# A change to a kernel

A Trainium2 kernel in Tile. Each change is traced through the code before it is run; then its result is given, and at the end why.

## The inputs

From the reference program:

~~~python
D_MODEL = 1024
BATCH = 1
SEQ = 512
DEPTH = 2
POOL_GROUPS = 4
POOL_GROUP_DIM = D_MODEL // 16
POOL_WIDTH = POOL_GROUPS * POOL_GROUP_DIM
POOL_WINDOWS = (2, 4, 8, 16)
MLA_HEADS = 8
MLA_NOPE_DIM = D_MODEL // 16
MLA_ROPE_DIM = D_MODEL // 32
MLA_V_DIM = D_MODEL // 16
MLA_Q_RANK = 3 * D_MODEL // 8
MLA_KV_RANK = D_MODEL // 4
MLA_QK_DIM = MLA_NOPE_DIM + MLA_ROPE_DIM
MLA_WIDTH = MLA_HEADS * MLA_V_DIM
ROPE_THETA = 10000.0
Q_BLOCK = 128
LRU_WIDTH = D_MODEL // 4
LRU_HEADS = 4
LRU_HEAD_DIM = LRU_WIDTH // LRU_HEADS
CONV_WIDTH = 4
LRU_C = 8.0
N_BRANCH = 3
D_FF = 4 * D_MODEL
EPS = 1e-6
IN_POOL_END = POOL_WIDTH
IN_Q_END = IN_POOL_END + MLA_Q_RANK
IN_KV_END = IN_Q_END + MLA_KV_RANK + MLA_ROPE_DIM
IN_LRU_END = IN_KV_END + LRU_WIDTH
IN_COLS = IN_LRU_END + N_BRANCH * D_MODEL
HEAD_DIM = 128
BLOCK = 128
GRID_W = 64
NEG_INF = -1e30
RET_HEADS = D_MODEL // 256
RET_DK = 128
RET_DV = 256
RET_CHUNK = 128
RET_THETA = 10000.0
SWA_HEADS = D_MODEL // HEAD_DIM
def setup_inputs(seed=0):
    out = dict(first_inputs(seed))
    for name, value in second_inputs(seed + 1).items():
        if name != "x":
            out[name + "_2"] = value
    return out
def setup_inputs(seed=0):
    import zlib
    import numpy as np
    out = dict(_drawn_inputs(seed))
    spreads = {}
    factors = {'g_q': 8.0,
     'g_kv': 4.527,
     'b_lru_a': 8.0,
     'b_lru_x': 8.0,
     'b_gate': 8.0,
     'ret_norm_2': 2.884,
     'swa_q_norm_2': 8.0,
     'swa_k_norm_2': 8.0,
     'swa_sink_2': 8.0,
     'ax_q_norm_2': 8.0,
     'ax_k_norm_2': 8.0}
    for name, (base, spread) in spreads.items():
        noise = np.random.default_rng([zlib.crc32(name.encode()), seed]).standard_normal(out[name].shape)
        drawn = base * np.exp(spread * noise) if base else spread * noise
        out[name] = __import__('jax').numpy.asarray(drawn.astype(out[name].dtype))
    for name, factor in factors.items():
        out[name] = (out[name] * factor).astype(out[name].dtype)
    return out
~~~

## The kernel

This version passes the check below. Parts that the changes do not touch are left out, as marked.

~~~python
import contextlib
import math
import numpy as np
import concourse.bass as bass
import concourse.tile as tile
from concourse import mybir
F32 = mybir.dt.float32
F32R = mybir.dt.float32r
I32 = mybir.dt.int32
AF = mybir.ActivationFunctionType
ALU = mybir.AluOpType
AX = mybir.AxisListType
S = 512
D = 1024
P = 128
KD = D // P
FF = 4 * D
KF = FF // P
NB = S // P
EPS = 1e-6
NEG = -1e30
HM = 8
QK = 96
QR = 384
KVR = 256
ROPE = 32
POOL0, QL0, KV0, KR0, LRU0, GATE0 = 0, 256, 640, 896, 928, 1184
RH = 4
SWH = 8
GW = 64
AHEAD = 3
NP = 8
def _rng(a, n=P):
    return tuple(range(a, a + n))
def _gemm(name, l, cols, k0=0, nk=KD):
    return [(name, l, _rng((k0 + k) * P), tuple(cols)) for k in range(nk)]
def _pairs(cols):
    return tuple(tuple(cols[i:i + P]) for i in range(0, len(cols), P))
def slab_ckv(l, i):
    return _gemm("w_in", l, _rng(KV0 + P * i))
def slab_kr(l):
    kr = list(range(KR0, KR0 + 32))
    sw = kr[16:] + kr[:16]
    return _gemm("w_in", l, kr + sw + kr + sw)
def slab_in(l, c0):
    return _gemm("w_in", l, _rng(c0))
def q_cols(h):
    nope = list(range(h * QK, h * QK + 64))
    rp = list(range(h * QK + 64, h * QK + 96))
    sw = rp[16:] + rp[:16]
    return nope + rp + sw if h % 2 == 0 else rp + sw + nope
def slab_qup(l, n):
    out = []
    for t in range(8 * n, 8 * n + 8):
        h, k = divmod(t, 3)
        out.append(("w_q_up", l, _rng(k * P), tuple(q_cols(h))))
    return out
def slab_kn(l):
    out = []
    for j in range(HM // 2):
        cols = _rng(2 * j * P, 64) + _rng((2 * j + 1) * P, 64)
        for k in range(2):
            out.append(("w_kv_up", l, _rng(k * P), cols))
    return out
def slab_v(l):
    out = []
    for k in range(2):
        for j in range(4):
            cols = _rng(2 * j * P + 64, 64) + _rng((2 * j + 1) * P + 64, 64)
            out.append(("w_kv_up", l, _rng(k * P), cols))
    return out
def slab_diag(l):
    out = []
    for name in ("w_pool_grp", "w_lru_a", "w_lru_x"):
        for c in range(2):
            out.append((name, (l, 2 * c), "diag", None))
    return out + [None, None]
def slab_cat_a(l, n):
    out = []
    for d in (2 * n, 2 * n + 1):
        for k in range(2):
            out.append(("w_pool_proj", l, _rng(k * P), _rng(d * P)))
        for k in range(2):
            out.append(("w_lru_proj", l, _rng(k * P), _rng(d * P)))
    return out
def slab_cat_b(l, n):
    return [("w_mla_o", l, _rng(k * P), _rng(d * P)) for d in (2 * n, 2 * n + 1) for k in range(4)]
def slab_tok(name, l, c0, half):
    out = []
    for k in range(4 * half, 4 * half + 4):
        for j in range(2):
            out.append((name, l, _rng(k * P), _rng(c0 + j * P)))
    return out
def slab_out(name, l, k0, n):
    return [(name, l, _rng((k0 + k) * P), _rng(d * P)) for d in (2 * n, 2 * n + 1) for k in range(4)]
def ax_cols(c0):
    return [c0 + i for i in list(range(0, 32)) + list(range(64, 96)) + list(range(32, 64)) + list(range(96, 128))]
def slab_up(name, l, f):
    w = _gemm(name, l, _rng(f * P))
    return w[0::2] + w[1::2]
def ffn_plan(n1, n2, l):
    up = lambda p: [slab_up(n1, l, 2 * p), slab_up(n1, l, 2 * p + 1)]
    out = [_gemm(n1, l, _rng(f * P)) for f in range(4)]
    for j in range(1, KF // 4 + 1):
        for e in range(2):
            if j < KF // 4:
                out += up(2 * j + e)
            out += [slab_out(n2, l, 4 * (j - 1), 2 * e + i) for i in range(2)]
    return out
SWA_FILL = (0, 4, None, 8)
R_Q, R_K, R_V, R_G, S_Q, S_K, S_V = 0, 512, 1024, 2048, 3072, 4096, 4352
# ... lines 112 to 143 left out
        qs = range(4) if g == 0 else range(2 * g + 2, 2 * g + 4)
# ... lines 145 to 157 left out
def vec_plan():
    at, n = {}, 0
    for name, w in (
        ("g_mix", 16), ("g_ffn", 16), ("g_q", 6), ("g_kv", 4), ("pool_scale", 4), ("conv_w", 16), ("conv_b", 4),
        ("b_lru_a", 4), ("b_lru_x", 4), ("b_gate", 48), ("g_final", 8), ("norm_mix_2", 16), ("norm_mlp_2", 16),
        ("ret_norm_2", 8), ("swa_q_norm_2", 1), ("swa_k_norm_2", 1), ("ax_q", 1), ("ax_k", 1),
        ("sink", 8), ("soft", 12),
    ):
        at[name] = n
        n += w
    return at, n
def const_tables():
    f = np.float32
    def angles(pos, dim, theta=10000.0):
        inv = f(theta) ** (-np.arange(0, dim, 2, dtype=f) / f(dim))
        return (pos.astype(f)[None, :] * inv.astype(f)[:, None]).astype(f)
# ... lines 174 to 187 left out
    sel = np.zeros((P, P), f)
    for m in range(P):
        sel[m % 32, m] = sel[32 + m % 32, m] = 1.0
    cst = np.concatenate([tab_e, tab_o, mask, ident, sel, cnt.reshape(P, -1)], axis=1).astype(f)
    diff = (np.arange(896)[None, :] - 384 - np.arange(P)[:, None]).astype(f)
    a = angles(pos, 128)
    ret = np.concatenate([np.tile(np.cos(a), (2, 1)), np.concatenate([np.sin(a), -np.sin(a)])], axis=1)
    ar, ac = angles(pos // GW, 64), angles(pos % GW, 64)
    a = np.concatenate([ar, ac])
    ax = np.concatenate([np.tile(np.cos(a), (2, 1)), np.concatenate([np.sin(a), -np.sin(a)])], axis=1)
# ... lines 198 to 201 left out
def window_places():
    f = np.float32
    rel = np.arange(3 * P)[None, :] - P - np.arange(P)[:, None]
    n = np.abs(rel)
    large = 8 + (np.log(np.maximum(n, 1).astype(f) / f(8)) / f(math.log(16.0)) * f(8)).astype(np.int32)
    bucket = np.where(rel > 0, 16, 0) + np.where(n < 8, n, np.minimum(large, 15))
    return bucket, n <= P
LINE = 256
SMALL = 128
class Lined:
    def __init__(self, pool, small=None):
        self.pool, self.small = pool, small
    def tile(self, shape, dtype, **kw):
        n = math.prod(shape[1:])
        little = n * 4 <= SMALL
        line = SMALL if little else LINE
        full = -(-n * 4 // line) * line // 4
        t = (self.small if little else self.pool).tile([shape[0], full], dtype, **kw)
        if full != n:
            t = t[:, 0:n]
        if len(shape) > 2:
            ax = "abcd"[:len(shape) - 1]
            t = t.rearrange("p (%s) -> p %s" % (" ".join(ax), " ".join(ax)), **dict(zip(ax, shape[1:])))
        return t
def build(tc, a, upto=None):
    nc = tc.nc
    plan = slab_plan()
    V, NV = vec_plan()
    es = contextlib.ExitStack()
    def pool(name, bufs, stack=es, **kw):
        if kw.get("space") is not None:
            return stack.enter_context(tc.tile_pool(name=name, bufs=bufs, **kw))
        kw["reuse_waits"] = "tile"
        return Lined(stack.enter_context(tc.tile_pool(name=name, bufs=bufs, **kw)), smallp)
    es.enter_context(tc.tile_pool(name="edge", bufs=1, side="right")).tile([P, 56], F32, name="edge")
    smallp = es.enter_context(tc.tile_pool(name="small", bufs=1, reuse_waits="tile"))
    smallp.tile([P, SMALL // 4], F32, name="even")
    cpool = pool("const", 1)
# ... lines 240 to 245 left out
    def ps(tag):
        t = psp.tile([P, S], F32, name="ps_" + tag, tag=tag, bufs={"acc": 3, "s": 2, "tr": 2, "o": 1}[tag])
        return t
    vec = cpool.tile([P, NV], F32, name="vec")
    nc.sync.dma_start(vec, a["vec"])
    def vc(name, i=0, n=1):
        return vec[:, V[name] + i:V[name] + i + n]
# ... lines 253 to 259 left out
    def fetch_up():
        i = pos[0]
        pos[0] += 2
        wa, wb = [rawp.tile([P, 8, P], F32, name="w") for _ in range(2)]
        for j, w in enumerate((wa, wb)):
            nc.sync.dma_start(w, a["w"][i + j])
        h = hip.tile([P, 8, P], F32R, name="h")
        lo = lop.tile([P, 8, P], F32R, name="lo")
        a1, a2, b1, b2 = wa[:, 0:4], wa[:, 4:8], wb[:, 0:4], wb[:, 4:8]
        nc.scalar.activation(h, wa, AF.Copy)
        s1 = up["p"].tile([P, 4, P], F32, name="s1")
# ... lines 271 to 276 left out
        for src in (a1, b1, s1, a2, b2):
            fh = up["p"].tile([P, 4, P], F32R, name="sh", bufs=7)
            fl = up["p"].tile([P, 4, P], F32R, name="sl", bufs=7)
# ... lines 280 to 282 left out
    def take_up(wanta, wantb):
        i = pos[1]
        assert plan[i] == wanta and plan[i + 1] == wantb, i
        pos[1] += 2
        if pos[0] <= i:
            fetch_up()
        return slabs.pop(i)
    def fetch(parts=1, after=None):
# ... lines 291 to 296 left out
        w = rawp.tile([P, 8, P], F32, name="w")
        h = hip.tile([P, 8, P], F32R, name="h")
        lo = lop.tile([P, 8, P], F32R, name="lo")
        for j in range(parts):
            c = slice(8 // parts * j, 8 // parts * (j + 1))
            nc.sync.dma_start(w[:, c], a["w"][i, :, c])
            nc.scalar.activation(h[:, c], w[:, c], AF.Copy)
            nc.vector.tensor_sub(lo[:, c], w[:, c], h[:, c].bitcast(F32))
# ... lines 305 to 307 left out
    def slab(want):
        i = pos[1]
        assert plan[i] == want, (i, plan[i][0], want[0])
        pos[1] += 1
        ahead()
        return slabs.pop(i)
    def ahead():
        while pos[0] < min(len(plan), pos[1] + AHEAD) and not (up.get("hold") and pos[0] in ups):
            fetch()
    def mm3(out, w, x, first, last):
        nc.tensor.matmul(out, w[0], x[0], start=first, stop=False)
        nc.tensor.matmul(out, w[0], x[1], start=False, stop=False)
        nc.tensor.matmul(out, w[1], x[0], start=False, stop=last)
    def mul(out, x, y, eng=None):
        (eng or nc.vector).tensor_mul(out, x, y)
    def add(out, x, y, eng=None):
        (eng or nc.vector).tensor_add(out, x, y)
    def stt(out, x, s, y, op0=ALU.mult, op1=ALU.mult):
        nc.vector.scalar_tensor_tensor(out, x, s, y, op0=op0, op1=op1)
    def split(hi, lo, src, scale=None):
        if scale is None:
            nc.scalar.activation(hi, src, AF.Copy)
            nc.vector.tensor_sub(lo, src, hi.bitcast(F32))
        else:
            nc.scalar.activation(hi, src, AF.Copy, scale=scale)
            stt(lo, src, scale, hi.bitcast(F32), op1=ALU.subtract)
    onesf = cpool.tile([P, P], F32, name="onesf")
    nc.vector.memset(onesf, 1.0)
    ones = cpool.tile([P, P], F32R, name="ones")
    nc.vector.tensor_copy(ones, onesf)
    ident = cpool.tile([P, P], F32, name="ident")
    rt = cpool.tile([P, 2 * NB], F32, name="rt")
    xh = cpool.tile([P, KD, S], F32R, name="xh")
    xl = cpool.tile([P, KD, S], F32R, name="xl")
    def gemm(w, acc=None, k0=0, nk=KD, x=None):
        acc = acc if acc is not None else ps("acc")
        for k in range(nk):
            xx = (xh[:, k], xl[:, k]) if x is None else x(k)
            mm3(acc, (w[0][:, k0 + k], w[1][:, k0 + k]), xx, k == 0, k == nk - 1)
        return acc
    def gemm2(w0, w1):
        accs = [ps("tr"), ps("tr")]
        for ks in (range(KD - 1), (KD - 1,)):
            for acc, w in zip(accs, (w0, w1)):
                for k in ks:
                    mm3(acc, (w[0][:, k], w[1][:, k]), (xh[:, k], xl[:, k]), k == 0, k == KD - 1)
        return accs
    class Sum:
        def __init__(self, own=None, tag="ssq"):
            self.s = nrm.tile([P, S], F32, name=tag) if own is None else own
            self.n = 0
        def add(self, src, scale=None, eng=None):
            dst = self.s if self.n == 0 else nrm.tile([P, S], F32, name="sq", bufs=2)
            if scale is None:
                nc.scalar.activation(dst, src, AF.Square)
            else:
                nc.scalar.activation(dst, src, AF.Square, scale=scale)
            if self.n:
                add(self.s, self.s, dst, eng)
            self.n += 1
        def tokens(self, n, eps=EPS, tag="s"):
            t = ps(tag)
            for b in range(NB):
                nc.tensor.matmul(t[:, 2 * b:2 * b + 1], self.s[:, b * P:(b + 1) * P], onesf[:, 0:1],
                                     start=True, stop=True)
            m = small("tm")
            with tc.high_priority(offset=60):
                nc.vector.tensor_scalar(m, t[:, 0:2 * NB].rearrange("p (b t) -> p b t", t=2)[:, :, 0], 1.0 / n, eps,
                                        op0=ALU.mult, op1=ALU.add)
            return m
    def small(name, n=NB, bufs=3):
        return nrm.tile([P, n], F32, name=name, bufs=bufs)
    def rsqrt(m, n=NB):
        with tc.high_priority(offset=60):
            return newton(m, n)
    def newton(m, n):
        i, y, t = nrm.tile([P, n], I32, name="ti%d" % n, bufs=2), small("ty%d" % n, n), small("tt%d" % n, n)
        nc.vector.tensor_scalar(i, m.bitcast(I32), 1, None, op0=ALU.logical_shift_right)
        nc.vector.tensor_scalar(y.bitcast(I32), i, -1, 0x5F3759DF, op0=ALU.mult, op1=ALU.add)
        for _ in range(3):
            mul(t, y, y)
            stt(t, t, -0.5, m)
            stt(y, t, 1.5, y, op0=ALU.add)
        return y
    warm = cpool.tile([P, 1], F32, name="warm")
# ... lines 393 to 397 left out
    def bcast(cols, out=None, tag="o", name="rb"):
        hl = [nrm.tile([P, NB], F32R, name=n, bufs=2) for n in ("bh", "bl")]
        dg = nrm.tile([P, 2, S], F32R, name="ssp")
        with tc.high_priority(offset=60):
# ... lines 402 to 409 left out
        if out is None:
            out = nrm.tile([P, S], F32, name=name)
        with tc.high_priority(offset=60):
            nc.scalar.activation(out, t, AF.Copy)
        return out
    def split_x(d, src, g):
        split(xh[:, d], xl[:, d], src, g)
    H = S // 2
    def open_up():
        up["stack"] = contextlib.ExitStack()
        up["p"] = pool("up", 1, up["stack"], side="right")
        up["th"] = up["p"].tile([P, NB, 3, H], F32R, name="th")
        up["tl"] = up["p"].tile([P, NB, 3, H], F32R, name="tl")
    soft = cpool.tile([P, 12], F32, name="soft")
    soft4 = cpool.tile([P, 8], F32, name="soft4")
    def softplus():
        with tc.tile_pool(name="sf", bufs=1) as sf:
            v = vc("soft", 0, 12)
            T = {n: sf.tile([P, 12], F32, name="sf_" + n) for n in ("ab", "e", "t", "w", "w2", "p")}
# ... lines 429 to 443 left out
    def ffn(n1, n2, l, xs, sq, after, gx):
        with contextlib.ExitStack() as st:
# ... lines 446 to 450 left out
            X = {
# ... lines 452 to 460 left out
            KEY = {"p1": "a1", "p2": "a2", "p3": "s4", "p4": "b2", "p5": "s1", "p6": "s2", "p7": "s3"}
            SUMS = (("ta0", "p2", "m1"), ("u2", "p6", "m1"), ("u3", "p7", "u2"), ("tb1", "p5", "u3"),
                    ("w5", "p5", "u2"), ("ta1", "p3", "w5"), ("tb0", "p4", "u3"))
            class Pair:
                def __init__(self, p):
                    self.p = p
                    self.w = take_up(slab_up(n1, l, 2 * p), slab_up(n1, l, 2 * p + 1))
                    self.have = {}
                    self.t = []
                def get(self, name):
                    if name in ("ta0", "ta1", "tb0", "tb1"):
                        if not self.t:
                            self.t = [tp.tile([P, S], F32, name="t", bufs=4) for _ in range(2)]
                        j = int(name[2])
                        return self.t[name[1] == "b"][:, j * H:(j + 1) * H]
                    return tp.tile([P, H], F32, name=name, bufs=1 if name in ("w5", "u3") else 2)
# ... lines 477 to 492 left out
                def out(self):
                    for j, t in enumerate(self.t):
                        stt(t, t, 0.0, rb[0], op0=ALU.max)
                        square(2 * self.p + j, t)
            def square(f, t):
                yf = tp.tile([P, S], F32, name="yf", bufs=2)
                nc.scalar.activation(yf, t, AF.Square)
                y = yp.tile([P, 2, S], F32R, name="y")
                nc.scalar.activation(y[:, 0], t, AF.Square)
                nc.vector.tensor_sub(y[:, 1], yf, y[:, 0].bitcast(F32))
                ys[f] = y
            def forms(i):
                e, o = xs[2 * i], xs[2 * i + 1]
                ge, go = gx(2 * i), gx(2 * i + 1)
                half = lambda name, bufs: tp.tile([P, H], F32, name=name, bufs=bufs)
# ... lines 508 to 512 left out
                t = tp.tile([P, S], F32, name="t", bufs=4)
# ... lines 514 to 520 left out
            def ff2(g, n):
                w = slab(slab_out(n2, l, 4 * g, n))
                for i in range(2):
                    d = 2 * n + i
                    acc = gemm(w, k0=4 * i, nk=4, x=lambda k: (ys[4 * g + k][:, 0], ys[4 * g + k][:, 1]))
                    add(xs[d], xs[d], acc)
                    if g == KF // 4 - 1:
                        after(d)
# ... lines 529 to 535 left out
            for f in range(4):
# ... lines 537 to 540 left out
                t = tp.tile([P, S], F32, name="t", bufs=4)
                stt(t, accs[f], 0.0, rb[0], op0=ALU.max)
                square(f, t)
                if f == 1:
                    up["hold"] = False
                    ahead()
            for i, t1 in enumerate(t1s):
                split(xh[:, 2 * i, H:], xl[:, 2 * i, H:], t1)
            for j in range(1, KF // 4 + 1):
                for e in range(2):
# ... lines 551 to 562 left out
    xd = dram.tile([P, KD, S], F32, name="xd")
    md = dram.tile([P, KD, S], F32, name="md")
    def mixer1(l, getr, xsrc, xs, mkpool):
# ... lines 566 to 569 left out
        for nm in ("tabqe", "tabqo"):
            tabq.append(latp.tile([P, S], F32, name=nm))
        maskt = latp.tile([P, S], F32, name="maskt")
        nc.sync.dma_start(maskt, a["cst"][:, 2 * S:3 * S])
        rq, rqn = latp.tile([P, NB], F32, name="rq"), latp.tile([P, NB], F32, name="rqn")
        kp = latp.tile([P, 2, 2, S], F32R, name="kp")
        xx = lambda t: (lambda k: (t[k][:, 0], t[k][:, 1]))
        with contextlib.ExitStack() as st:
            ap = pool("pa", 1, st)
            cnt = ap.tile([P, 2, 17], F32, name="cnt")
            nc.sync.dma_start(cnt, a["cst"][:, 3 * S + 2 * P:].rearrange("p (c s) -> p c s", c=2))
            sel = ap.tile([P, P], F32, name="sel")
            nc.sync.dma_start(sel, a["cst"][:, 3 * S + P:3 * S + 2 * P])
            for j in range(2):
                nc.sync.dma_start(tabq[j], a["cst"][:, j * S:(j + 1) * S])
            def t(name="t", bufs=6):
                return ap.tile([P, S], F32, name=name, tag="t", bufs=10)
            def pair(name, bufs):
                return ap.tile([P, 2, S], F32R, name=name, bufs=bufs)
            PAD = 16
            ci = 2 * l
            w0 = slab(slab_in(l, LRU0))
            accs = gemm2(w0, slab(slab_in(l, LRU0 + P)))
            accs.append(gemm(slab(slab_in(l, POOL0))))
            y = getr()
            accs.append(gemm(slab(slab_in(l, POOL0 + P))))
            rb = bcast(y)
            us = []
            for acc in accs:
                u = ap.tile([P, PAD + S], F32, name="u", bufs=4)
# ... lines 600 to 602 left out
            def latent(keys, sq):
                out = []
                for k in keys:
                    acc = gemm(slab(k))
                    z = ap.tile([P, S], F32, name="z", bufs=5)
                    mul(z, acc, rb)
                    out.append(z)
                    sq.add(z)
                return out
# ... lines 612 to 614 left out
            for c in range(2):
# ... lines 616 to 618 left out
                for lv in range(n_lv):
                    nx = ap.tile([P, PAD + S], F32, name="sh", bufs=3)
# ... lines 621 to 626 left out
                f = t("mx")
                for src, rows in ((low, slice(0, 64)), (cur, slice(64, P))):
                    mul(src[rows, PAD:PAD + 16], src[rows, PAD:PAD + 16], cnt[rows, c, 0:16])
                    nc.vector.tensor_scalar_mul(src[rows, PAD + 16:], src[rows, PAD + 16:], cnt[rows, c, 16:17])
                    nc.vector.tensor_sub(f[rows], src[rows, PAD:], u[rows, PAD:])
                mp = pair("cp", 2)
                split(mp[:, 0], mp[:, 1], f)
                mixed.append(mp)
            wd = slab(slab_diag(l))
            lru, poolo = [], []
            for c in range(2):
                mp = mixed[c]
                acc = ps("s")
                mm3(acc, (wd[0][:, c], wd[1][:, c]), (mp[:, 0], mp[:, 1]), True, True)
                pp = pair("pp", 2)
                split(pp[:, 0], pp[:, 1], acc, vc("pool_scale", ci + c))
                poolo.append(pp)
            acc = gemm(slab(slab_kr(l)))
# ... lines 645 to 648 left out
            for c in range(2):
# ... lines 650 to 653 left out
                for j in range(3):
                    stt(v, u[:, PAD - 3 + j:PAD - 3 + j + S], wv(j), v, op1=ALU.add)
                cp = pair("cp", 2)
                split(cp[:, 0], cp[:, 1], v)
                cs.append((v, cp))
            sqq = Sum(own=t("sqq"))
            zq = latent([slab_in(l, QL0)], sqq)
            acc = ps("s")
            nc.tensor.matmul(acc, sel[0:64], f[0:64], start=True, stop=True)
            for j, sl in ((0, slice(64, P)), (1, slice(0, 64))):
                split(kp[sl, j, 0], kp[sl, j, 1], acc[sl])
            for c in range(2):
                cp = cs[c][1]
                for j, (lst, nm) in enumerate(((rs, "b_lru_a"), (iis, "b_lru_x"))):
                    acc = ps("s")
                    jj = 2 + 2 * j + c
                    mm3(acc, (wd[0][:, jj], wd[1][:, jj]), (cp[:, 0], cp[:, 1]), True, True)
                    g = t("ri")
                    nc.scalar.activation(g, acc, AF.Sigmoid, bias=vc(nm, ci + c))
# ... lines 673 to 678 left out
            for c in range(2):
# ... lines 680 to 682 left out
                mul(rs[c], av, av)
                stt(ths[c], rs[c], 1.0, ths[c], op0=ALU.add)
                mul(iis[c], iis[c], cs[c][0])
            for c in range(2):
# ... lines 687 to 689 left out
                nc.vector.tensor_tensor_scan(v, avs[c], iis[c], 0.0, op0=ALU.mult, op1=ALU.add)
                lp = pair("lp", 2)
                split(lp[:, 0], lp[:, 1], v)
                lru.append(lp)
            def latents():
                rkv = bcast(rsqrt(sqkv.tokens(KVR)), out=t("rkv"))
                for i in range(2):
                    f = t("cn")
                    stt(f, zkv[i], vc("g_kv", ci + i), rkv)
                    pr = latp.tile([P, 2, S], F32R, name="ckv", bufs=2)
                    split(pr[:, 0], pr[:, 1], f)
# ... lines 701 to 703 left out
                for i in range(3):
                    pr = latp.tile([P, 2, S], F32R, name="qlat", bufs=3)
                    split(pr[:, 0], pr[:, 1], zq[i], vc("g_q", 3 * l + i))
                    qlat.append(pr)
            def branch(d, gi, wc, k0, prs):
                acc = gemm(slab(slab_in(l, GATE0 + P * gi)))
                z = t("gz")
                mul(z, acc, rb)
                nc.scalar.activation(z, z, AF.Sigmoid, bias=vc("b_gate", 24 * l + gi))
                yacc = gemm(wc, k0=k0, nk=2, x=xx(prs))
                mul(z, z, yacc)
                return z
# ... lines 716 to 732 left out
        oT = [otp.tile([P, 2, S], F32R, name="oT", bufs=4) for _ in range(HM // 2)]
        zg = []
        with contextlib.ExitStack() as st:
            bp = pool("pb", 1, st)
            wv = slab(slab_v(l))
            for b in range(NB):
                acc = ps("acc")
# ... lines 740 to 746 left out
                pr = bp.tile([P, 2, S], F32R, name="vt", bufs=4)
# ... lines 748 to 751 left out
            for h in range(HM):
# ... lines 753 to 759 left out
                    acc = ps("acc")
# ... lines 761 to 764 left out
                acc = ps("acc")
                for k in range(3):
                    mm3(acc, qw[3 * h + k], xx(qlat)(k), k == 0, k == 2)
                f = bp.tile([P, S], F32, name="qf", bufs=1)
                mul(f, acc, tabq[e])
                q = bp.tile([P, 2, S], F32R, name="q", bufs=2)
                split(q[:, 0], q[:, 1], f)
                mx = bp.tile([P, NB], F32, name="mx", bufs=3)
                sm = bp.tile([P, NB], F32, name="sm", bufs=3)
                pt = []
                for b in range(NB):
# ... lines 776 to 782 left out
                    p = bp.tile([P, S], F32, name="p", bufs=5)
# ... lines 784 to 793 left out
                for kb in range(NB):
# ... lines 795 to 797 left out
                    pr = bp.tile([P, 2, S], F32R, name="pt", bufs=3)
# ... lines 799 to 811 left out
                z = xsp.tile([P, S], F32, name="zg", bufs=8)
# ... lines 813 to 815 left out
        with contextlib.ExitStack() as st:
            cp_ = pool("pc", 1, st)
            mm_ = lambda: cp_.tile([P, S], F32, name="m", bufs=7)
            mg = []
            for d in range(KD):
# ... lines 821 to 829 left out
                pr = cp_.tile([P, 2, S], F32R, name="mg", bufs=8)
# ... lines 831 to 835 left out
            for d in range(KD):
# ... lines 837 to 839 left out
                xs.append(xsp.tile([P, S], F32, name="zg", bufs=8))
# ... lines 841 to 844 left out
    def outproj(name, k0, ps_, xs, after=None, ns=range(4)):
        for n in ns:
            w = slab(slab_out(name, 0, k0, n))
            for i in range(2):
                d = 2 * n + i
                acc = gemm(w, k0=4 * i, nk=4, x=lambda k: (ps_[k][:, 0], ps_[k][:, 1]))
                add(xs[d], xs[d], acc)
                if after:
                    after(d)
    def values(name, c0, mk):
        w0, w1 = slab(slab_tok(name, 0, c0, 0)), slab(slab_tok(name, 0, c0, 1))
        out = []
        for b in range(NB):
            acc = ps("acc")[:, 0:256]
            for k in range(KD):
                w = (w0, w1)[k // 4]
                kk = 2 * (k % 4)
                wk = [w[i][:, kk:kk + 2].rearrange("p a b -> p (a b)") for i in range(2)]
                x0, x1 = xh[:, k, b * P:(b + 1) * P], xl[:, k, b * P:(b + 1) * P]
                nc.tensor.matmul(acc, x0, wk[0], start=k == 0, stop=False)
                nc.tensor.matmul(acc, x0, wk[1], start=False, stop=False)
                nc.tensor.matmul(acc, x1, wk[0], start=False, stop=k == KD - 1)
            v = mk()
            split(v[:, 0], v[:, 1], acc, rt[:, b:b + 1])
            out.append(v)
        return out
    def rope(mk, acc, tabs):
        t1, t2 = mk("rp1"), mk("rp2")
        mul(t1, acc, tabs[0])
        mul(t2[0:64], acc[64:P], tabs[1][64:P])
        mul(t2[64:P], acc[0:64], tabs[1][0:64])
        add(t1, t1, t2, nc.gpsimd)
        return t1
    def sums(t, i, sp):
        for b in range(NB):
            o = t[:, 2 * (NB * i + b):2 * (NB * i + b) + 1]
            nc.tensor.matmul(o, sp[:, b * P:(b + 1) * P], onesf[:, 0:1], start=True, stop=True)
    def kstats(sps):
        t = ps("s")
        for i, sp in enumerate(sps):
            sums(t, i, sp)
        m = small("tk8", 2 * NB)
        with tc.high_priority(offset=60):
            for i in range(2):
                c = slice(i * NB, (i + 1) * NB)
                src = t[:, 2 * NB * i:2 * NB * (i + 1)].rearrange("p (b t) -> p b t", t=2)[:, :, 0]
                stt(m[:, c], src, 1.0 / P, rt[:, NB:])
            nc.vector.tensor_scalar_add(m, m, EPS)
            y = rsqrt(m, 2 * NB)
            for i in range(2):
                mul(y[:, i * NB:(i + 1) * NB], y[:, i * NB:(i + 1) * NB], rt[:, 0:NB])
        return [y[:, 0:NB], y[:, NB:]]
    def square(f, acc):
        nc.scalar.activation(f, acc, AF.Square)
        return f
    def qstats(qs, sps):
        t = ps("s")
        for i, sp in enumerate(sps):
            sums(t, i, sp)
        with tc.high_priority(offset=60):
            for i in range(2):
                src = t[:, 2 * NB * i:2 * NB * (i + 1)].rearrange("p (b t) -> p b t", t=2)[:, :, 0]
                stt(qs[:, i], src, 1.0 / P, rt[:, NB:])
            qscale(qs)
    def qscale(qs):
        q2 = qs.rearrange("p h b -> p (h b)")
        nc.vector.tensor_scalar_add(q2, q2, EPS)
        y = rsqrt(q2, 2 * NB)
        for i in range(2):
            stt(qs[:, i], y[:, i * NB:(i + 1) * NB], P ** -0.5, rt[:, 0:NB])
        return qs
    def span(near, b):
        return (max(0, b - 1) * P, min(NB, b + 2) * P) if near else (0, S)
    def scores(mp, q, k, qs, bias, sink, near):
        mx = mp.tile([P, NB], F32, name="mx", bufs=3)
        sm = mp.tile([P, NB], F32, name="sm", bufs=3)
        pt = []
        for b in range(NB):
            lo, hi = span(near, b)
            n = hi - lo
            s = ps(("s", "tr")[b % 2])
            q0, q1 = q[:, 0, b * P:(b + 1) * P], q[:, 1, b * P:(b + 1) * P]
            nc.tensor.matmul(s[:, :n], q0, k[:, 0, lo:hi], start=True, stop=False)
            nc.tensor.matmul(s[:, :n], q0, k[:, 1, lo:hi], start=False, stop=False)
            nc.tensor.matmul(s[:, :n], q1, k[:, 0, lo:hi], start=False, stop=True)
            p = mp.tile([P, S], F32, name="p", bufs=NP)
            c = slice(b, b + 1)
            if near:
                j0 = lo - (b - 1) * P
                stt(p[:, :n], s[:, :n], qs[:, c], bias[:, j0:j0 + n], op1=ALU.add)
                nc.vector.reduce_max(out=mx[:, c], in_=p[:, :n], axis=AX.X)
                nc.vector.tensor_scalar(mx[:, c], mx[:, c], sink, -1.0, op0=ALU.max, op1=ALU.mult)
                nc.scalar.activation(p[:, :n], p[:, :n], AF.Exp, bias=mx[:, c], accum_out=sm[:, c])
                es = mp.tile([P, 1], F32, name="es", bufs=4)
                nc.scalar.activation(es, mx[:, c], AF.Exp, bias=sink)
                add(sm[:, c], sm[:, c], es)
            else:
                nc.vector.reduce_max(out=mx[:, c], in_=s[:, :n], axis=AX.X)
                stt(mx[:, c], mx[:, c], -1.0, qs[:, c])
                nc.scalar.activation(p[:, :n], s[:, :n], AF.Exp, scale=qs[:, c], bias=mx[:, c], accum_out=sm[:, c])
            nc.vector.reciprocal(sm[:, c], sm[:, c])
# ... lines 946 to 948 left out
    def weigh(mp, pt, v, vcol, oT, near):
# ... lines 950 to 952 left out
        def times(i, kb):
            b0, b1 = (max(0, kb - 1), min(NB, kb + 2)) if near else (0, NB)
            c0, c1 = b0 * P, b1 * P
            pr = prs[i]
            f1 = S if i == 0 else c1
            vv = v[kb]
            v0, v1 = vv[:, 0, vcol:vcol + P], vv[:, 1, vcol:vcol + P]
            nc.tensor.matmul(o[:, c0:f1], v0, pr[:, 0, c0:f1], start=i == 0, stop=False)
            nc.tensor.matmul(o[:, c0:c1], v0, pr[:, 1, c0:c1], start=False, stop=False)
            nc.tensor.matmul(o[:, c0:c1], v1, pr[:, 0, c0:c1], start=False, stop=i == NB - 1)
        for i, kb in enumerate(order):
# ... lines 964 to 968 left out
            pr = mp.tile([P, 2, S], F32R, name="pt", bufs=3)
# ... lines 970 to 978 left out
    def even(getr, xs, finish):
# ... lines 980 to 982 left out
        yo = lambda: op.tile([P, 2, S], F32R, name="yo", bufs=8)
        ys, sw = [], []
        with contextlib.ExitStack() as st:
            mp = pool("rt", 1, st)
            mk = lambda name: mp.tile([P, S], F32, name=name, tag="tmp", bufs=8)
# ... lines 988 to 993 left out
            tab = mp.tile([P, 2, S], F32, name="tab")
            nc.sync.dma_start(tab, a["rope_ret"].rearrange("p (c s) -> p c s", c=2))
            def head_end(y, h, of, gs):
                rr = bcast(y, out=mk("rr"), tag="s")
                for i in range(2):
                    stt(of[i], of[i], vc("ret_norm_2", 2 * h + i), rr)
                    mul(of[i], of[i], gs[i])
                    y = yo()
                    split(y[:, 0], y[:, 1], of[i])
                    ys.append(y)
            def gated(acc):
                f = mk("gs")
                mul(f, acc, rb)
                nc.scalar.activation(f, f, AF.Silu)
                return f
# ... lines 1009 to 1012 left out
            for h in range(RH):
                qk = []
                for i, c0 in enumerate((R_Q, R_K)):
                    acc = accs[i] if h == 0 else gemm(slab(_gemm(e, 0, _rng(c0 + P * h))))
                    f = rope(mk, acc, (tab[:, 0], tab[:, 1]))
                    t = mp.tile([P, 2, S], F32R, name="rqk", bufs=4)
# ... lines 1019 to 1026 left out
                vs = values(e, R_V + 256 * h, lambda: mp.tile([P, 2, 256], F32R, name="rv", bufs=5))
                if h == 0:
                    later(mk("r1"))
                dt = mp.tile([P, 896], F32, name="dt", bufs=1)
                nc.sync.dma_start(dt, dd[h])
                q, k = qk
                os_ = [ps("o"), ps("tr")]
                for jb in range(NB):
                    s = ps("s")
                    k0, k1 = k[:, 0, jb * P:(jb + 1) * P], k[:, 1, jb * P:(jb + 1) * P]
                    mm3(s, (k0, k1), (q[:, 0], q[:, 1]), True, True)
                    f = mk("sf")
                    c = 384 - P * jb
                    stt(f, s, P ** -0.5, dt[:, c:c + S])
                    pr = mp.tile([P, 2, S], F32R, name="rs", bufs=3)
                    split(pr[:, 0], pr[:, 1], f)
                    for i in range(2):
                        vv = vs[jb][:, :, i * P:(i + 1) * P]
# ... lines 1045 to 1047 left out
                for i in range(2):
                    f = mk("of")
                    nc.scalar.activation(f, os_[i], AF.Copy)
                    sq.add(f)
                    of.append(f)
                done = (sq, h, of, gs)
            kacc = gemm2(*[slab(_gemm(e, 0, _rng(S_K + P * i))) for i in range(2)])
            y = rsqrt(done[0].tokens(256))
            sv = values(e, S_V, lambda: op.tile([P, 2, 256], F32R, name="v", bufs=4))
            head_end(y, *done[1:])
        with contextlib.ExitStack() as st:
            mp = pool("sw", 1, st)
            mk = lambda name: mp.tile([P, S], F32, name=name, tag="m", bufs=4)
            qs, qq, sp = {}, {}, {}
            def query(h):
                if h >= SWH:
                    return
                acc = gemm(slab(_gemm(e, 0, _rng(S_Q + P * h))))
                q = mp.tile([P, 2, S], F32R, name="q", bufs=4)
                split(q[:, 0], q[:, 1], acc, vc("swa_q_norm_2"))
                sp[h % 2] = square(mk("qsf"), acc)
                qq[h] = q
            def scale(g):
                if g < SWH // 2:
                    qs[g] = mp.tile([P, 2, NB], F32, name="qs", bufs=3)
                    qstats(qs[g], [sp[0], sp[1]])
            ys_k = kstats([square(mk("ksq"), acc) for acc in kacc])
            query(0)
            ks = []
            for i in range(2):
                m = bcast(ys_k[i], out=mk("km"))
                f = mk("kf")
                stt(f, kacc[i], vc("swa_k_norm_2"), m)
                k = mp.tile([P, 2, S], F32R, name="k", bufs=2)
                split(k[:, 0], k[:, 1], f)
                ks.append(k)
            query(1)
            scale(0)
            def probs(h):
                bias = mp.tile([P, 384], F32, name="bias", bufs=2)
                nc.sync.dma_start(bias, a["bias"][h])
                return scores(mp, qq[h], ks[h // 4], qs[h // 2][:, h % 2], bias, vc("sink", h), True)
            def mix(h, pt):
                oT = yo()
                weigh(mp, pt, sv, P * (h // 4), oT, True)
                sw.append(oT)
            for g in range(SWH // 2):
# ... lines 1095 to 1115 left out
    def odd(getr, xs, finish):
        o = "w_in_odd_2"
        w0 = slab(_gemm(o, 0, ax_cols(D)))
        accs = gemm2(w0, slab(_gemm(o, 0, ax_cols(D + P))))
        rt_, later = getr()
        outer = contextlib.ExitStack()
        op = pool("oo", 1, outer)
        with contextlib.ExitStack() as st:
            mp = pool("ax", 1, st)
            mk = lambda name: mp.tile([P, S], F32, name=name, tag="m", bufs=4)
            mkp = lambda: mp.tile([P, 2, S], F32R, name="pt", bufs=3)
            tab = mp.tile([P, 2, S], F32, name="tab")
            nc.sync.dma_start(tab, a["rope_ax"].rearrange("p (c s) -> p c s", c=2))
            early = lambda name: mp.tile([P, S], F32, name=name, tag="p", bufs=NP)
            tk = [early("tk") for _ in range(2)]
            for i in range(2):
                nc.vector.tensor_scalar_mul(tk[i], tab[:, i], vc("ax_k"))
            sqk = [square(early("ksq"), acc) for acc in accs]
            fk = [rope(early, acc, tk) for acc in accs]
            for i in range(2):
                nc.vector.tensor_scalar_mul(tab[:, i], tab[:, i], vc("ax_q"))
            oTs, qs, qq, sp = [], {}, {}, {}
            def query(h):
                if h >= 8:
                    return
                acc = gemm(slab(_gemm(o, 0, ax_cols(P * h))))
                sp[h % 2] = square(mp.tile([P, S], F32, name="qsf", bufs=2), acc)
                f = rope(mk, acc, (tab[:, 0], tab[:, 1]))
                q = mp.tile([P, 2, S], F32R, name="q", bufs=3)
                split(q[:, 0], q[:, 1], f)
                qq[h] = q
            def scale(g):
                if g < 4:
                    qs[g] = mp.tile([P, 2, NB], F32, name="qs", bufs=3)
                    qstats(qs[g], [sp[0], sp[1]])
            query(0)
            vs = values(o, D + 256, lambda: mp.tile([P, 2, 256], F32R, name="v", bufs=4))
            ys_k = kstats(sqk)
            query(1)
            ks = []
            for i in range(2):
                m = bcast(ys_k[i], out=mk("km"))
                mul(fk[i], fk[i], m)
                k = mp.tile([P, 2, S], F32R, name="k", bufs=2)
                split(k[:, 0], k[:, 1], fk[i])
                ks.append(k)
            scale(0)
            probs = lambda h: scores(mp, qq[h], ks[h // 4], qs[h // 2][:, h % 2], None, None, False)
            def mix(h, pt):
                oT = op.tile([P, 2, S], F32R, name="yo", bufs=8)
                weigh(mp, pt, vs, P * (h // 4), oT, False)
                oTs.append(oT)
# ... lines 1168 to 1182 left out
    dd = dram.tile([RH, P, 896], F32, name="dd")
    def decays(c, t):
        df = t("df")
        half = slice(448 * c, 448 * c + 448)
        nc.sync.dma_start(df[:, 0:448], a["diff"][:, half])
        for h in range(RH):
            f, g = t("df1"), t("df2")
            nc.vector.tensor_scalar(f[:, 0:448], df[:, 0:448], 0.0, soft[:, 4 + h:5 + h], op0=ALU.max, op1=ALU.mult)
            nc.vector.tensor_scalar(g[:, 0:448], df[:, 0:448], 0.0, soft[:, 8 + h:9 + h], op0=ALU.min, op1=ALU.mult)
            nc.vector.tensor_sub(f[:, 0:448], g[:, 0:448], f[:, 0:448])
            nc.scalar.activation(f[:, 0:448], f[:, 0:448], AF.Exp)
            nc.sync.dma_start(dd[h][:, half], f[:, 0:448])
    out = a["out"]
    def dump(xs):
        for d in range(KD):
            nc.sync.dma_start(out[:, d], xs[d])
    sq = Sum()
    with contextlib.ExitStack() as st0:
        x0 = pool("x0", KD, st0)
        xt = []
        def load(d):
            xt.append(x0.tile([P, S], F32, name="x0t"))
            nc.sync.dma_start(xt[d], a["xT"][:, d])
            split_x(d, xt[d], vc("g_mix", d))
# ... lines 1207 to 1216 left out
    for l in range(2):
# ... lines 1218 to 1227 left out
            def after(d):
                nc.sync.dma_start(xd[:, d], xs[d])
                split_x(d, xs[d], vc("g_mix", 8 + d))
                sq.add(xs[d])
# ... lines 1232 to 1235 left out
        else:
            gg = cpool.tile([P, KD], F32, name="gg")
            mul(gg, vc("g_final", 0, 8), vc("norm_mix_2", 0, 8))
            sg = Sum(tag="sg")
            def after(d):
                split_x(d, xs[d], gg[:, d:d + 1])
                sq.add(xs[d])
                sg.add(xs[d], vc("g_final", d), nc.gpsimd)
# ... lines 1244 to 1251 left out
        with tc.high_priority(offset=60):
# ... lines 1253 to 1256 left out
        def later(out):
            y1 = newton(m1, NB)
            r1b = bcast(y1, out=out)
            for d in range(KD):
                stt(xs[d], xs[d], vc("g_final", d), r1b)
# ... lines 1262 to 1264 left out
        def finish(d):
            split_x(d, xs[d], vc("norm_mlp_2", 8 * l + d))
            sq.add(xs[d])
# ... lines 1268 to 1274 left out
            def after(d):
                split_x(d, xs[d], vc("norm_mix_2", 8 + d))
                sq2.add(xs[d])
        else:
            def after(d):
                nc.sync.dma_start(out[:, d], xs[d])
# ... lines 1281 to 1286 left out
            def getr2(sq2=sq2):
                y = rsqrt(sq2.tokens(D))
                with tc.high_priority(offset=60):
                    nc.vector.tensor_copy(rt[:, 0:NB], y)
                    mul(rt[:, NB:], y, y)
                return y, lambda out: None
    assert pos[1] == len(plan)
    es.close()
def _chunks(v):
    return v.reshape(-1, P).T
def device_inputs(inp):
# ... lines 1298 to 1317 left out
    V, NV = vec_plan()
    vec = np.zeros((P, NV), np.float32)
    def put(name, val):
        vec[:, V[name]:V[name] + val.shape[1]] = val
# ... lines 1322 to 1326 left out
    for n, src in (("ax_q", "ax_q_norm_2"), ("ax_k", "ax_k_norm_2")):
# ... lines 1328 to 1338 left out
def kernel(**inputs):
# ... lines 1340 to 1343 left out
    args = {n: nc.dram_tensor(n, v.shape, mybir.dt.from_np(v.dtype), kind="ExternalInput").ap()
            for n, v in arrays.items()}
    args["out"] = nc.dram_tensor("out", (P, KD, S), F32, kind="ExternalOutput").ap()
# ... lines 1347 to 1352 left out
~~~

## The check

Each version is built for the chip and then run in the instruction-level simulator with its race detector on. The run must end, and the outputs must be finite and agree with the reference within bounds. A version can fail by a data race, a semaphore race, a deadlock, NaN or inf, wrong values, a read of memory that it has not written, or a refusal by the build. The simulator fills memory that was never written with NaN and refuses most reads of bytes that still belong to an earlier tile. Tile gives a tile its slot at its first write; tiles of one tag take their slots in the order in which the code first writes them, while other ready work may be reordered; a deadlock over slots is found when the kernel is built.

## Change 1, to the kernel above

~~~diff
--- before.py
+++ after.py
@@ -333,6 +333,10 @@
             stt(lo, src, scale, hi.bitcast(F32), op1=ALU.subtract)
     onesf = cpool.tile([P, P], F32, name="onesf")
     nc.vector.memset(onesf, 1.0)
+    halves = cpool.tile([P, 2], F32, name="halves")
+    nc.vector.memset(halves, 0.0)
+    for i in range(2):
+        nc.vector.memset(halves[64 * i:64 * i + 64, i:i + 1], 1.0)
     ones = cpool.tile([P, P], F32R, name="ones")
     nc.vector.tensor_copy(ones, onesf)
     ident = cpool.tile([P, P], F32, name="ident")
@@ -576,14 +580,16 @@
         xx = lambda t: (lambda k: (t[k][:, 0], t[k][:, 1]))
         with contextlib.ExitStack() as st:
             ap = pool("pa", 1, st)
+            def t(name="t", bufs=6):
+                return ap.tile([P, S], F32, name=name, tag="t", bufs=10)
             cnt = ap.tile([P, 2, 17], F32, name="cnt")
             nc.sync.dma_start(cnt, a["cst"][:, 3 * S + 2 * P:].rearrange("p (c s) -> p c s", c=2))
-            sel = ap.tile([P, P], F32, name="sel")
-            nc.sync.dma_start(sel, a["cst"][:, 3 * S + P:3 * S + 2 * P])
+            selt = t("sel")
+            nc.sync.dma_start(selt[:, 0:P], a["cst"][:, 3 * S + P:3 * S + 2 * P])
+            sel = ap.tile([P, P], F32R, name="sel")
+            nc.vector.tensor_copy(sel, selt[:, 0:P])
             for j in range(2):
                 nc.sync.dma_start(tabq[j], a["cst"][:, j * S:(j + 1) * S])
-            def t(name="t", bufs=6):
-                return ap.tile([P, S], F32, name=name, tag="t", bufs=10)
             def pair(name, bufs):
                 return ap.tile([P, 2, S], F32R, name=name, bufs=bufs)
             PAD = 16
@@ -658,8 +664,11 @@
                 cs.append((v, cp))
             sqq = Sum(own=t("sqq"))
             zq = latent([slab_in(l, QL0)], sqq)
+            fs = pair("cp", 2)
+            split(fs[0:64, 0], fs[0:64, 1], f[0:64])
             acc = ps("s")
-            nc.tensor.matmul(acc, sel[0:64], f[0:64], start=True, stop=True)
+            for i in range(2):
+                nc.tensor.matmul(acc, sel[0:64], fs[0:64, i], start=i == 0, stop=i == 1)
             for j, sl in ((0, slice(64, P)), (1, slice(0, 64))):
                 split(kp[sl, j, 0], kp[sl, j, 1], acc[sl])
             for c in range(2):
@@ -875,36 +884,33 @@
         mul(t2[64:P], acc[0:64], tabs[1][0:64])
         add(t1, t1, t2, nc.gpsimd)
         return t1
-    def sums(t, i, sp):
+    def squares(sp, i, acc):
+        rows = slice(64 * i, 64 * i + 64)
+        for j in range(2):
+            nc.scalar.activation(sp[j][rows], acc[64 * j:64 * j + 64], AF.Square)
+    def sums(sp):
+        t = ps("s")
+        add(sp[0], sp[0], sp[1])
         for b in range(NB):
-            o = t[:, 2 * (NB * i + b):2 * (NB * i + b) + 1]
-            nc.tensor.matmul(o, sp[:, b * P:(b + 1) * P], onesf[:, 0:1], start=True, stop=True)
-    def kstats(sps):
-        t = ps("s")
-        for i, sp in enumerate(sps):
-            sums(t, i, sp)
+            nc.tensor.matmul(t[:, 2 * b:2 * b + 2], sp[0][:, b * P:(b + 1) * P], halves, start=True, stop=True)
+        return t[:, 0:2 * NB].rearrange("p (b t) -> p t b", t=2)
+    def kstats(sp):
+        t = sums(sp)
         m = small("tk8", 2 * NB)
         with tc.high_priority(offset=60):
             for i in range(2):
                 c = slice(i * NB, (i + 1) * NB)
-                src = t[:, 2 * NB * i:2 * NB * (i + 1)].rearrange("p (b t) -> p b t", t=2)[:, :, 0]
-                stt(m[:, c], src, 1.0 / P, rt[:, NB:])
+                stt(m[:, c], t[:, i], 1.0 / P, rt[:, NB:])
             nc.vector.tensor_scalar_add(m, m, EPS)
             y = rsqrt(m, 2 * NB)
             for i in range(2):
                 mul(y[:, i * NB:(i + 1) * NB], y[:, i * NB:(i + 1) * NB], rt[:, 0:NB])
         return [y[:, 0:NB], y[:, NB:]]
-    def square(f, acc):
-        nc.scalar.activation(f, acc, AF.Square)
-        return f
-    def qstats(qs, sps):
-        t = ps("s")
-        for i, sp in enumerate(sps):
-            sums(t, i, sp)
+    def qstats(qs, sp):
+        t = sums(sp)
         with tc.high_priority(offset=60):
             for i in range(2):
-                src = t[:, 2 * NB * i:2 * NB * (i + 1)].rearrange("p (b t) -> p b t", t=2)[:, :, 0]
-                stt(qs[:, i], src, 1.0 / P, rt[:, NB:])
+                stt(qs[:, i], t[:, i], 1.0 / P, rt[:, NB:])
             qscale(qs)
     def qscale(qs):
         q2 = qs.rearrange("p h b -> p (h b)")
@@ -1065,13 +1071,18 @@
                 acc = gemm(slab(_gemm(e, 0, _rng(S_Q + P * h))))
                 q = mp.tile([P, 2, S], F32R, name="q", bufs=4)
                 split(q[:, 0], q[:, 1], acc, vc("swa_q_norm_2"))
-                sp[h % 2] = square(mk("qsf"), acc)
+                if h % 2 == 0:
+                    sp[0] = [mk("qsf") for _ in range(2)]
+                squares(sp[0], h % 2, acc)
                 qq[h] = q
             def scale(g):
                 if g < SWH // 2:
                     qs[g] = mp.tile([P, 2, NB], F32, name="qs", bufs=3)
-                    qstats(qs[g], [sp[0], sp[1]])
-            ys_k = kstats([square(mk("ksq"), acc) for acc in kacc])
+                    qstats(qs[g], sp[0])
+            ksq = [mk("ksq") for _ in range(2)]
+            for i, acc in enumerate(kacc):
+                squares(ksq, i, acc)
+            ys_k = kstats(ksq)
             query(0)
             ks = []
             for i in range(2):
@@ -1130,7 +1141,9 @@
             tk = [early("tk") for _ in range(2)]
             for i in range(2):
                 nc.vector.tensor_scalar_mul(tk[i], tab[:, i], vc("ax_k"))
-            sqk = [square(early("ksq"), acc) for acc in accs]
+            sqk = [early("ksq") for _ in range(2)]
+            for i, acc in enumerate(accs):
+                squares(sqk, i, acc)
             fk = [rope(early, acc, tk) for acc in accs]
             for i in range(2):
                 nc.vector.tensor_scalar_mul(tab[:, i], tab[:, i], vc("ax_q"))
@@ -1139,7 +1152,9 @@
                 if h >= 8:
                     return
                 acc = gemm(slab(_gemm(o, 0, ax_cols(P * h))))
-                sp[h % 2] = square(mp.tile([P, S], F32, name="qsf", bufs=2), acc)
+                if h % 2 == 0:
+                    sp[0] = [mp.tile([P, S], F32, name="qsf", bufs=2) for _ in range(2)]
+                squares(sp[0], h % 2, acc)
                 f = rope(mk, acc, (tab[:, 0], tab[:, 1]))
                 q = mp.tile([P, 2, S], F32R, name="q", bufs=3)
                 split(q[:, 0], q[:, 1], f)
@@ -1147,7 +1162,7 @@
             def scale(g):
                 if g < 4:
                     qs[g] = mp.tile([P, 2, NB], F32, name="qs", bufs=3)
-                    qstats(qs[g], [sp[0], sp[1]])
+                    qstats(qs[g], sp[0])
             query(0)
             vs = values(o, D + 256, lambda: mp.tile([P, 2, 256], F32R, name="v", bufs=4))
             ys_k = kstats(sqk)
~~~

### Trace

1. The hunks in order.
- H1: new const tile `halves` [128,2] F32, one full memset and two half memsets on VectorE.
- H2: `t` moves up. `selt` is a new tile of tag "t" (10 slots), DMA into columns 0:128. `sel` becomes F32R, written by `tensor_copy`.
- H3: new `fs = pair("cp", 2)`, a further tile of tag "cp" (2 slots). One fp32 matmul becomes two F32R matmuls into `ps("s")`.
- H4: `square` becomes `squares` (four half-partition activations per pair of heads). `sums` adds two tiles and does 4 matmuls with 2 output columns. `kstats` and `qstats` read `t[:, i]`.
- H5: `even`: both "qsf" tiles (tag "m", 4 slots) are made at even h; `ksq` pair.
- H6 to H8: `odd`: `sqk` (tag "p", 8 slots), "qsf" (2 slots), `qstats(qs[g], sp[0])`.

2. H1. Rows 0:64 get (1,0), rows 64:128 get (0,1). All bytes are written by the first memset, and Tile orders the two overwrites. The half memsets start at partitions 0 and 64, both quadrant starts. The tile is 8 bytes per partition, padded by `Lined` to 128, and goes to `smallp`. Nothing reads it unwritten.

3. H2. `selt[:, 0:P]` is written by the DMA and read once, over the same columns. `sel` is written whole by the copy, and its values 0 and 1 survive rounding to F32R. `selt` is the first write of tag "t" and its only reader depends only on the DMA, so its slot frees early and cannot join a cycle. Space: `sel` stays 512 bytes, and tag "t" keeps 10 slots.

4. H3, the tag "cp", in code order for l = 0. The tag is the name, `bufs=2`.
- `mp = pair("cp", 2)` for c = 0, 1: tiles 1 and 2, slots A and B. Reader: `mm3(acc, (wd..), (mp[:, 0], mp[:, 1]))` in the pool loop.
- `cp = pair("cp", 2)` for c = 0, 1: tiles 3 and 4. They take A and B after those matmuls end. They are kept in `cs`.
- `fs = pair("cp", 2)`: tile 5, written by `split(fs[0:64, 0], fs[0:64, 1], f[0:64])`.
- The readers of tiles 3 and 4 come later in the code: `cp = cs[c][1]`, then `mm3(acc, (wd[0][:, jj], wd[1][:, jj]), (cp[:, 0], cp[:, 1]), True, True)` for j = 0, 1.
So at the first write of `fs` both slots are held. `fs` needs tile 3 or tile 4 released, and each release needs both gate groups of that c.

5. Can those gate matmuls be moved ahead of the `fs` write? Ready work may be reordered, so the answer depends on what they need. Their inputs `wd` and `cp` exist already. Their output is `acc = ps("s")`, tag "s", 2 slots. The order of "s" tiles in the code:
- s1, s2: the pool matmuls, released after `split(pp...)`.
- s3: the `sel` accumulator, `acc = ps("s")` straight after the `fs` split.
- s4, s5: gate groups for c = 0. s6, s7: gate groups for c = 1.
Tiles of one tag are first written in code order, so s4 is not written before s3. The first write of s3 is `nc.tensor.matmul(acc, sel[0:64], fs[0:64, i], start=i == 0, ...)` at i = 0, which reads `fs[0:64, 0]`.

6. The chain: the `fs` write waits for a "cp" slot; tile 3 is released after the writes of s4 and s5; s4 follows the first write of s3; s3 reads `fs`. The same holds through tile 4 with s6 and s7. Neither slot can free. In the passing code s3 read `f`, of tag "t", and needed no "cp" slot, which is why two slots were enough there. Lines 645 to 653 and 673 to 678 are left out, but the printed gate loop reads `cs[c][1]` after s3 in any case, so they cannot shorten the life of tiles 3 and 4. This is a cycle over slots on every schedule, and such a cycle is found at build.

7. H3 otherwise. `f` is the name last bound before this point; lines 645 to 648 are left out, and the old matmul read the same `f[0:64]`. Rows 0:64 of both halves of `fs` are written and only those are read. Both operands start at partition 0 and are F32R. `start` is on i = 0 and `stop` on i = 1, output [128,512] in one bank. The sum hi + lo reproduces `f`. No second fault.

8. H4 values. `squares(sp, i, acc)` writes `sp[0][64i:64i+64]` = acc[0:64]² and `sp[1][64i:64i+64]` = acc[64:128]². After i = 0 and 1 both tiles are full. `add` gives rows 0:64 for head 0 and rows 64:128 for head 1. For b = 0 the matmul writes columns 0:2, for b = 3 columns 6:8; column 2b + i is the sum for head i. `"p (b t) -> p t b"` makes `t[:, i]` the columns i, i+2, i+4, i+6. All 8 columns are written. Each `start=True` clears bits only, per the Trainium skill page "PSUM — Partial Sum Buffer", and no group accumulates, so earlier columns keep their data. The `add` has two SBUF inputs, both at partition 0. The activations shift partitions (input 64:128 to output 0:64) on ScalarE; the Trainium skill does not say whether that is refused, so this stays a minor open point.

9. H5, tag "m", 4 slots. First writes: ksq0, ksq1, then qsf0 and qsf1 in `query(0)`, which fill the 4 slots. `ksq` frees after `sums` in `kstats`, which needs only an "s" slot; `kacc` is in "tr". Then km0 and kf0 take the two freed slots. km1 follows when km0 is read by its `stt`, kf1 when kf0 is split. `query(1)` writes rows 64:128 of tiles already placed. `scale(0)` frees both. `bcast` uses PSUM tag "o", which nothing here holds. The prologue completes with 2 slots circulating. Lines 1095 to 1115, the order of `query` and `scale`, are left out.

10. H6 to H8. Tag "p": tk 2, ksq 2, rope 4, total 8 as before. "qsf" has 2 slots, both taken at even h and both freed by `sums`; an even `query` waits for the preceding `scale`, and the loop lines 1168 to 1182 are left out. `kstats(sqk)` reads tiles fully written by the two `squares` calls.

11. Weighing. The cycle of steps 4 to 6 rests on printed lines, is certain on every schedule, and sits in the first call of `mixer1`, ahead of all H4 to H8 code. A refusal of the partition-shifted activations is only possible. The forecast is a deadlock over the "cp" and "s" slots, reported when the kernel is built.

Verdict before the run: it deadlocks (chance of passing: 6 in 100).

### Result

The version deadlocked.

~~~text
DeadlockException: Deadlock detected!
Tile cp_662 (needed by I-663, InstActivation from kernel.py::329) is waiting for a slot of tag 'cp' (without tag= or offset=, a tile's tag is its name) of pool 'pa' (bufs=2); all of that tag's slots are held by cp_616, cp_624.
Tile ps_acc_876 (needed by I-877, InstMatmult from kernel.py::318) is waiting for a slot of tag 'acc' of pool 'ps' (bufs=3); all of that tag's slots are held by ps_acc_806, ps_acc_834, ps_acc_848.
Tile h_843 (needed by I-846, InstActivation from kernel.py::303) is waiting for a slot of tag 'h' (without tag= or offset=, a tile's tag is its name) of pool 'hi' (bufs=4); all of that tag's slots are held by h_394, h_629, h_795, h_801.
Tile w_1047 (needed by I-1050, InstDMACopy from kernel.py::302) is waiting for a slot of tag 'w' (without tag= or offset=, a tile's tag is its name) of pool 'raw' (bufs=3); all of that tag's slots are held by w_842, w_884, w_928.
If the tiles on a line above must be live at the same time, raise bufs= for their tag or give some of them another tag.
  line 1362, in kernel: with tile.TileContext(nc) as tc:
~~~

## Trying a fix

Steps 4 to 6 found this fault: cp_662, needed by I-663 in `split` (line 329), is `fs`; cp_616 and cp_624 are the two convolution tiles kept in `cs`, filling bufs=2. The acc, h and w lines are likely its followers. `lp`, unused until later, supplies a slot.

~~~diff
--- before.py
+++ after.py
@@ -665,5 +665,5 @@
             sqq = Sum(own=t("sqq"))
             zq = latent([slab_in(l, QL0)], sqq)
-            fs = pair("cp", 2)
+            fs = pair("lp", 2)
             split(fs[0:64, 0], fs[0:64, 1], f[0:64])
             acc = ps("s")
~~~

The first printed `lp` tiles come after the gate groups, so `fs` finds an empty slot, feeds the two `sel` matmuls and is released. The two scan tiles then fit in the 2 slots, the second waiting at most for those matmuls. No space is added. Remaining risks are left-out lines and the later, still unrun code: the partition-shifted squares and the "m" slots of `even`. Both look sound on the printed lines. Chance of passing: 88 in 100.

The patched version passed the check.

The run confirms that `fs` under `lp` leaves no slot cycle and that the rest of the change builds and agrees with the reference in the simulator; it was not run on a chip. The patch cures the fault for the check and keeps the whole change. At most, the second scan's `lp` tile waits for the `sel` matmuls. That `lp` is free before the scans is a guess at left-out lines. A third `cp` slot, untried, would cost 4 KiB per partition.

## Why change 1 failed

The rule comes from the check's statement: a tile gets its slot at its first write, and tiles of one tag are first written in code order. A wait for a slot is therefore also a wait for every last reader of the tile that holds it, and for whatever those readers wait for.

On a chip. The build stops while the instructions are being ordered, so no program exists and nothing reaches a chip.

The trace in hindsight. Steps 4 to 6 decided it and hold: the "cp" count matches the message, and the "s" order, which the message does not name, follows from the printed code and the check's statement. The patched version keeps `squares`, `sums` and `halves`, which settles the open point of step 8 for the check: the build accepts the partition-shifted activations. It also settles the slot doubts of steps 9 and 10, whose loop order of `query` and `scale` was left out. Step 7 rested on left-out lines for `f`, the list of "s" tiles in step 5 on left-out lines holding no further one, which the cycle does not need because it asks only that s3 come before the gate groups, and step 9 on the partly unprinted `bcast`.

To carry over. When a change adds a tile under an existing name or tag in a Tile pool, count the tiles of that tag still live at its first write against `bufs`. If they fill it and their last readers come later in the code, check whether those readers wait for the new tile, through their data or through the slot or write order of another tag, as here where they write a tag whose earlier tile depends on the new one.
